# A change to a kernel

A Trainium2 kernel in raw Bass. Each change is traced through the code before it is run; then its result is given, and at the end why.

## The inputs

From the reference program:

~~~python
D_MODEL = 1024
BATCH = 1
SEQ = 256
DEPTH = 1
GRID_W = 64
CTX_LEN = 256
N_HEADS = 16
Q_RANK = 256
KV_RANK = 128
NOPE_DIM = 64
ROPE_DIM = 32
V_DIM = 64
ROPE_THETA = 10000.0
Q_BLOCK = 128
ATTN_SCALE = (NOPE_DIM + ROPE_DIM) ** -0.5
CONV_CH = D_MODEL
CONV_WIDTH = 31
CONV_HALF = CONV_WIDTH // 2
P_HEADS = 8
N_KEYS = 128
N_EXPERTS = N_KEYS * N_KEYS
P_DK = 256
P_TOPK = 16
P_CHUNK = 128
EPS = 1e-6
OFF_Q = 0
OFF_KV = Q_RANK
OFF_CONV = Q_RANK + KV_RANK + ROPE_DIM
OFF_GATE = OFF_CONV + 2 * CONV_CH
N_IN = OFF_GATE + 2 * D_MODEL
CHUNK = 64
QBLOCK = 128
SB_HEADS = 8
SB_HEAD_DIM = 64
SB_WIDTH = SB_HEADS * SB_HEAD_DIM
HG_HEADS = 8
HG_KDIM = 64
HG_VDIM = 64
HG_WIDTH = HG_HEADS * HG_KDIM
HG_VWIDTH = HG_HEADS * HG_VDIM
N_BRANCHES = 2
N_GROUPS = 4
EXPERTS_PER_GROUP = 4
N_EXPERTS_2 = N_GROUPS * EXPERTS_PER_GROUP
TOP_K_INNER = 2
D_EXPERT = 512
IN_COLS = 3 * SB_WIDTH + 2 * HG_WIDTH + 2 * HG_VWIDTH + N_BRANCHES * D_MODEL
_drawn_inputs = setup_inputs
def setup_inputs(seed=0):
    out = dict(first_inputs(seed))
    for name, value in second_inputs(seed + 1).items():
        if name != "x":
            out[name + "_2"] = value
    return out
def setup_inputs(seed=0):
    import zlib
    import numpy as np
    out = dict(_drawn_inputs(seed))
    spreads = {}
    factors = {'q_norm_g': 8.0,
     'kv_norm_g': 3.707,
     'conv_b': 2.738,
     'conv_ln_g': 2.699,
     'conv_ln_b': 5.574,
     'ln1_g_2': 3.234,
     'hg_norm_g_2': 15.208,
     'hg_lb_logits_2': 6.24,
     'b_router_expert_2': 59.312,
     'final_g_2': 7.487,
     'ln2_g_2': 8.0,
     'b_router_group_2': 8.0}
    for name, (base, spread) in spreads.items():
        noise = np.random.default_rng([zlib.crc32(name.encode()), seed]).standard_normal(out[name].shape)
        drawn = base * np.exp(spread * noise) if base else spread * noise
        out[name] = __import__('jax').numpy.asarray(drawn.astype(out[name].dtype))
    for name, factor in factors.items():
        out[name] = (out[name] * factor).astype(out[name].dtype)
    return out
~~~

## The kernel

This version passes the check below. Parts that the changes do not touch are left out, as marked.

~~~python
from contextlib import ExitStack
import numpy as np
# ... lines 3 to 8 stand in the diff
ACT = mybir.ActivationFunctionType
AX = mybir.AxisListType
P = 128
D = 1024
T = 256
TT = T // P
K = D // P
EPS = 1e-6
SLOT = 4096
RING = 3
GRID_W = 64
HEADS, NOPE, ROPE, VD = 16, 64, 32, 64
# ... lines 21 to 24 left out
PH, TOPK, NKEYS = 8, 16, 128
EARLY = 36
MAIN = NKEYS - EARLY
SBH, SBD = 8, 64
# ... lines 29 to 31 left out
PAIRS = NEXP // 2
SEAT = 64
ROUNDS = T // SEAT
# ... lines 35 to 41 left out
    VEC[_name] = (_at, _n)
    _at += _n
NVEC = _at
# ... lines 45 to 51 stand in the diff
STATS = ["x", "ctx", "q", "kv", "mean", "var", "x1", "x2", "xb", "hg0", "hg1", "x3", "x4"]
def attention_order():
    n_units = HEADS * TT
# ... lines 55 to 79 left out
def tile_plan():
    readers, first = [], {}
    def add(name, n, reader):
        first[name] = len(readers)
# ... lines 84 to 86 left out
    for kind, n in first_order():
# ... lines 88 to 93 left out
    at = {}
    for kind, n in attention_order():
# ... lines 96 to 105 left out
    for kind, n in second_order():
# ... lines 107 to 118 left out
    return readers, first, at
def build(nc, w, out):
    readers, TILE, ATT = tile_plan()
    order = attention_order()
    with ExitStack() as ctx:
        def sb(name, shape, dt=F32):
# ... lines 125 to 135 stand in the diff
        mod = sb("mod", [P, 48, 2])
        cT = sb("cT", [P, K, 2])
        cS = sb("cS", [P, K, 2])
        gx = sb("gx", [P, 4, K])
        lbv = sb("lbv", [P, 6, 4])
        row_max, row_bias, row_sum, row_inv = (sb(n, [P, 32]) for n in ("row_max", "row_bias", "row_sum", "row_inv"))
        gate_sum = sb("gate_sum", [P, TT * PH])
        psD = [ctx.enter_context(nc.psum_tensor(f"psD{i}", [P, 512], F32)) for i in range(4)]
        psY = ctx.enter_context(nc.psum_tensor("psY", [P, 2048], F32))
        ident, ones, iota = cst[:, 0:128], cst[:, 128:256], cst[:, 256:384]
# ... lines 146 to 149 left out
        def ar(at, *shape):
            n = int(np.prod(shape))
            v = arena[:, at:at + n]
            if len(shape) == 2:
                v = v.rearrange("p (a b) -> p a b", a=shape[0])
            if len(shape) == 3:
                v = v.rearrange("p (a b c) -> p a b c", a=shape[0], b=shape[1])
            return v
# ... lines 158 to 187 left out
        gate_all = ar(0, NKEYS, T)
        conv_w = pick[:].rearrange("p a t -> p (a t)")[:, 0:K * TAPS]
        xn = ar(14336, K, T)
        csq = ar(12288, K, T)
# ... lines 192 to 199 stand in the diff
        reset = ar(1280, 1024)
        sq2 = ar(2304, K, T)
        qs, ks, vs = ar(4352, 4, T), ar(5376, 4, T), ar(6400, TT, 512)
# ... lines 203 to 231 left out
        w_loaded = [sem(f"w_loaded{i}") for i in range(RING)]
        w_used = sem("w_used")
# ... lines 234 to 257 left out
        x_ready = sem("x_ready")
        qp_ready, sc_ready = sem("qp_ready"), sem("sc_ready")
        dmax_ready, gexp_ready, idx_ready = sem("dmax_ready"), sem("gexp_ready"), sem("idx_ready")
        chosen_ready, pick_ready = sem("chosen_ready"), sem("pick_ready")
        a_ready, b_ready, gb_done, gate_copied = sem("a_ready"), sem("b_ready"), sem("gb_done"), sem("gate_copied")
# ... lines 263 to 269 stand in the diff
        dl_ready, el_ready, xl_ready = sem("dl_ready"), sem("el_ready"), sem("xl_ready")
        zabs, sp_ready, nk_ready, arg_ready, a_exp, a_masked = (
            sem("zabs"), sem("sp_ready"), sem("nk_ready"), sem("arg_ready"), sem("a_exp"), sem("a_masked"))
# ... lines 273 to 279 left out
            sem("hidT_done"), sem("hidT_ready"), sem("hotT_done"), sem("hotT_ready"))
        yrow_act, yrow_dve, scattered = sem("yrow_act"), sem("yrow_dve"), sem("scattered")
# ... lines 282 to 288 stand in the diff
                if idx >= RING:
                    sp.wait_ge(w_used, idx - RING + 1)
                sp.dma_start(ring[idx % RING][:, 0:n], src).then_inc(w_loaded[idx % RING], 16)
            for i in range(4):
                load(STREAM["mod1"] + i, w["w_mod"][i])
            load(STREAM["w_in"], w["w_in"][0])
            for i in range(8):
                load(STREAM["glu_gate_mod2"] + 2 * i, w["w_in"][1 + 4 * (i % 2) + i // 2])
                load(STREAM["glu_gate_mod2"] + 2 * i + 1, w["w_mod"][4 + i])
            load(STREAM["w_uq"], w["w_uq"])
            load(STREAM["w_ukv"], w["w_ukv"], 2048)
            for i in range(4):
                load(STREAM["merge"] + i, w["w_o" if i % 2 == 0 else "w_pw"][i // 2])
            for i in range(2):
                load(STREAM["w_out"] + i, w["w_out"][i])
# ... lines 304 to 319 stand in the diff
            load(STREAM["branch2"] + 1, w["w_bhg"])
            for i in range(2):
                load(STREAM["w_out2"] + i, w["w_out2"][i])
            used = (2, 2, 4, 4, 5, 6)
            def expert_load(j, src):
                sp.dma_start(mslot[j][:, 0:SLOT], src).then_inc(m_loaded[j], 16)
            for j in range(3):
                sp.wait_ge(w_used, MOE0 + j - RING + 1)
                expert_load(j, w["experts"][j])
            sp.wait_ge(x_ready, 32)
            for j in range(3, 6):
                expert_load(j, w["experts"][j])
            sp.wait_ge(rounds_ready, 1)
            turns = sp.value_load(rounds[0:1, 1:2], min_val=PAIRS, max_val=PAIRS * ROUNDS)
            with sp.Fori(1, turns) as n:
                for j in range(6):
                    sp.wait_ge(m_used, n * 6 + (used[j] - 6))
                    expert_load(j, w["experts"][bass.ds(n % PAIRS * 6 + j, 1)].rearrange("a p n -> (a p) n"))
            for half in range(2):
                lo = half * K // 2
                sp.wait_ge(out_ready, lo + K // 2)
                sp.dma_start(out[:, lo * T:(lo + K // 2) * T],
                             hT[:, lo:lo + K // 2, :].rearrange("p k t -> p (k t)")).then_inc(stored, 16)
            sp.wait_ge(stored, 32)
        @block.tensor
        def _(pe):
            def use(idx):
                pe.wait_ge(w_loaded[idx % RING], 16 * (idx // RING + 1))
                return ring[idx % RING]
# ... lines 349 to 353 left out
            def group(dst, pairs, frees=0, after=None):
                for i, (a, b) in enumerate(pairs):
                    if after:
                        pe.wait_ge(after[0], after[1] + i + 1)
                    last = nc.tensor.matmul(dst, a, b, start=(i == 0), stop=(i == len(pairs) - 1))
                    if i == 0 and frees:
                        last.then_inc(w_used, frees)
                return last
            def stat(name, lhs, parts, n=T, frees=0):
# ... lines 363 to 365 left out
                group(aux(i % 2)[:, 0:n], [(lhs, x) for x in parts], frees).then_inc(stat_ready, 1)
            def chunks(a):
                return [a[:, k, :] for k in range(a.shape[1])]
# ... lines 369 to 376 stand in the diff
                    last = nc.tensor.matmul(aux(i % 2)[:, 0:T], ones, parts[:, k, :], start=(k == 0), stop=(k == K - 1))
                    if k == 0 and frees:
                        last.then_inc(w_used, frees)
                last.then_inc(stat_ready, 1)
            def modulation(b, idx, frees):
                wt = use(idx)
# ... lines 383 to 385 left out
                for k in range(K):
                    at = 32 * (k % 4)
                    last = nc.tensor.matmul(ps[at:at + 2, :], cS[:, k, :], wt[:, k * 512:(k + 1) * 512],
                                            start=k < 4, stop=k >= 4)
                    if k == 0 and frees:
                        last.then_inc(w_used, frees)
                last.then_inc(mparts_ready, 1)
            def modulation_sums(n, b):
                ps = tile(n)
                for i in range(2):
                    pe.wait_ge(mparts_copied, b + i + 1)
                    for f in range(4):
                        at = 8 * i + 2 * f
# ... lines 399 to 402 left out
            def pair(n, wt, f, src, frees=0, after=None):
                ps = tile(n)
                group(ps[:, 0:T], proj(wt, f, src), frees, after)
                group(ps[:, T:2 * T], proj(wt, f + 1, src)).then_inc(tile_ready, 1)
# ... lines 407 to 424 left out
            for kind, n in first_order():
                at = STREAM["glu_gate_mod2"]
# ... lines 427 to 440 left out
            for m in range(8):
                ps = tile(TILE["q"] + m)
                group(ps[:, 0:T], proj(wt, 2 * m, cqn, 2048, 2), 1 if m == 0 else 0)
                group(ps[:, T:2 * T], proj(wt, 2 * m + 1, cqn, 2048, 2)).then_inc(tile_ready, 1)
            wt = use(STREAM["w_ukv"])
            pe.wait_ge(qkv_norm_ready, 3)
            for h in range(HEADS):
                ps = tile(TILE["k"] + h)
                group(ps[0:NOPE, :], [(wt[:, h * NOPE:(h + 1) * NOPE], ckvn)]).then_inc(tile_ready, 1)
            for n in range(8):
                ps = tile(TILE["v"] + n)
                group(ps[:, :], [(ckvn[:, (n // 2) * P:(n // 2 + 1) * P],
                                  wt[:, D + (n % 2) * 512:D + (n % 2 + 1) * 512])]).then_inc(tile_ready, 1)
# ... lines 454 to 457 left out
            for kind, n in order:
                if kind == "S":
                    h, t = divmod(n, TT)
                    ps = tile(ATT[kind, n])
                    group(ps[:, :], [(qT[0:96, h, t * P:(t + 1) * P], kT[0:96, h, :])]).then_inc(tile_ready, 1)
# ... lines 463 to 476 left out
                else:
                    ps = tile(ATT[kind, n])
                    pe.wait_ge(pt_copied, 2 * n + 2)
                    lo = VD * (n % 2)
# ... lines 481 to 484 left out
            for m in range(8):
# ... lines 486 to 489 left out
                group(ps[:, T:2 * T], proj(wc, m % 4, convz)).then_inc(tile_ready, 1)
# ... lines 491 to 511 left out
            pe.sem_inc(early_ready, 2)
            with pe.Fori(0, EARLY // 12) as it:
                for j in range(6):
                    slot = (E0 + j // 2) % RING
                    if j % 2 == 0:
                        pe.wait_ge(w_loaded[slot], it * 16 + 16 * ((E0 + j // 2) // RING + 1))
                    pe.wait_ge(early_ready, it * 6 + (j + 1))
                    for i in range(2):
                        at = (2 * (j % 2) + i) * D
# ... lines 521 to 524 left out
            pe.wait_ge(early_ready, EARLY // 2 + 2)
# ... lines 526 to 532 left out
            pe.sem_inc(early_gated, 4)
            pe.sem_inc(gb_done, 4)
            with pe.Fori(0, T // 16) as it:
                for j in range(4):
                    pe.wait_ge(a_ready, it * 4 + (j + 1))
                    pe.wait_ge(b_ready, it * 2 + (j // 2 + 1))
                    pe.wait_ge(gate_copied, it * 4 + (j + 1))
                    pe.wait_ge(early_gated, it * 4 + (j + 1))
                    for i in range(4):
# ... lines 542 to 591 stand in the diff
                pair(TILE["qks"] + m, wt, 2 * (m % 2), hT, 1 if m == 2 else 0, None if m else (h_part, K))
            def by_token(n, wt, t, frees):
                ps = tile(n)
                group(ps[:, :], [(hT[:, k, t * P:(t + 1) * P], wt[:, k * 512:(k + 1) * 512]) for k in range(K)],
                      frees).then_inc(tile_ready, 1)
            wt = use(STREAM["w_in2"] + 2)
# ... lines 598 to 601 left out
            for kind, n in second_order():
# ... lines 603 to 609 left out
                elif kind == "z":
                    lo, hp = SBD * (n % 2), n // 2
                    ps = tile(i)
                    group(ps[:, 0:T], [(ks[lo:lo + SBD, hp, 0:P], qs[lo:lo + SBD, hp, :])])
                    group(ps[:, T:3 * P], [(ks[lo:lo + SBD, hp, P:T], qs[lo:lo + SBD, hp, P:T])]).then_inc(tile_ready, 1)
# ... lines 615 to 622 left out
            for level in range(LEVELS + 1):
# ... lines 624 to 628 left out
                for i in range(4):
                    ps = tile(TILE[f"level{level}"] + i)
                    for j in range(4):
                        lo, hp, st = 64 * (i % 2), 2 * (i // 2) + j // 2, j % 2
# ... lines 633 to 640 left out
            for half in range(2):
                ps = tile(TILE["across"] + half)
                for j in range(4):
                    hp, lo = j, 64 * half
# ... lines 645 to 647 left out
            def values(n, v, s, hp):
                ps = tile(n)
                for j in range(2):
                    h, lo = 2 * hp + j, 64 * j
# ... lines 652 to 669 left out
            for m in range(8):
                ps = tile(TILE["merge2"] + m)
                group(ps[:, 0:T], proj(wa, m, ysb, D, 4), 1 if m == 0 else 0)
                group(ps[:, T:2 * T], proj(wc, m, ohg, D, 4)).then_inc(tile_ready, 1)
# ... lines 674 to 721 left out
            turns = pe.value_load(rounds[0:1, 1:2], min_val=PAIRS, max_val=PAIRS * ROUNDS)
# ... lines 723 to 766 left out
        def _(act):
# ... lines 768 to 772 left out
            def fn(dst, src, f, **kw):
                return nc.scalar.activation(dst, src, f, **kw)
# ... lines 775 to 844 left out
            for h in range(HEADS):
                ps = take(TILE["k"] + h)
                fn(kT[0:NOPE, h, :], ps[0:NOPE, :], ACT.Copy).then_inc(tile_free["act"], 1)
            act.wait_ge(tile_free["act"], readers[:TILE["k"] + HEADS].count("act"))
            act.sem_inc(k_ready, HEADS)
            for n in range(8):
                ps = take(TILE["v"] + n)
                fn(V[:, n // 2, (n % 2) * 512:(n % 2 + 1) * 512], ps[:, :], ACT.Copy).then_inc(tile_free["act"], 1)
            act.wait_ge(tile_free["act"], readers[:TILE["v"] + 8].count("act"))
            act.sem_inc(v_ready, 8)
            def turned(n):
# ... lines 856 to 859 left out
                fn(PT[:, h % 2, :, t * P:(t + 1) * P], aux(2 + n % 2).rearrange("p (j q) -> p j q", j=4),
                   ACT.Copy).then_inc(pt_copied, 1)
            n_units = HEADS * TT
            for n in range(n_units + 1):
                if n < n_units:
# ... lines 865 to 871 left out
                    act.sem_inc(tile_free["act"], 1)
# ... lines 873 to 888 left out
            for m in range(8):
                ps = take(TILE["pq"] + m)
                fn(flat(qpT[:, 2 * m:2 * m + 2, :]), ps[:, :], ACT.Copy).then_inc(tile_free["act"], 1)
            act.wait_ge(tile_free["act"], readers[:TILE["pq"] + 8].count("act"))
            act.sem_inc(qp_ready, 8)
            for n in range(8):
                t, g = divmod(n, 4)
                ps = take(TILE["scores"] + n)
                fn(sc[:, t, 4 * g:4 * g + 4, :].rearrange("p a b -> p (a b)"), ps[:, :],
                   ACT.Copy).then_inc(tile_free["act"], 1)
            act.wait_ge(tile_free["act"], readers[:TILE["scores"] + 8].count("act"))
            act.sem_inc(sc_ready, 1)
            for n in range(EARLY // 2):
                act.wait_ge(early_done, n + 1)
                fn(flat(gate_all[:, 2 * n:2 * n + 2, :]), psD[n % 2][:, :], ACT.Gelu).then_inc(early_ready, 1)
# ... lines 904 to 910 left out
            act.sem_inc(gate_copied, 4)
# ... lines 912 to 917 left out
            def gates_out(it, j):
                act.wait_ge(gb_done, it * 4 + (j + 5))
                fn(by_tok[:, bass.ds(it * 16 + 4 * j, 4), EARLY:],
                   psD[j].rearrange("p (t e) -> p t e", t=4)[:, :, EARLY:], ACT.Copy).then_inc(gate_copied, 1)
            one_hot(0, 0)
            one_hot(0, 1)
            with act.Fori(0, T // 16 - 1) as it:
                for j in range(4):
                    gates_out(it, j)
                    if j % 2:
                        one_hot(it + 1, j // 2)
# ... lines 929 to 940 stand in the diff
            act.dma_start(reset, w["reset"]).then_inc(in_cst2, 16)
            root()
            act.wait_ge(lb_ready, 1)
            fn(lbv[:, 3:5, :], lbv[:, 1:3, :], ACT.Exp).then_inc(lb_exp, 1)
            act.wait_ge(stat_ready, STATS.index("x2") + 1)
            square_x(sq2, 2 * K)
            root()
            for m in range(4):
                ps = take(TILE["qks"] + m)
                dst = (qs if m < 2 else ks)[:, 2 * (m % 2):2 * (m % 2) + 2, :]
                fn(flat(dst), ps[:, :], ACT.Copy, scale=SBD ** -0.5 if m < 2 else 1.0).then_inc(tile_free["act"], 1)
            act.wait_ge(tile_free["act"], readers[:TILE["qks"] + 4].count("act"))
            act.sem_inc(blk2["qks"], 4)
            for t in range(TT):
                ps = take(TILE["vs"] + t)
                fn(vs[:, t, :], ps[:, :], ACT.Copy).then_inc(tile_free["act"], 1)
            places = [(d, i) for d in (qh, fh, ih, gh) for i in range(2)]
            for kind, n in second_order():
                i = TILE[f"{kind}{n}"]
                if kind == "p":
                    ps = take(i)
                    if n // 2 == 2:
                        dst = ih[:, n % 2, :]
                    else:
                        d, j = places[n]
                        dst = flat(d[:, 2 * j:2 * j + 2, :])
                    fn(dst, ps[:, :], ACT.Copy).then_inc(tile_free["act"], 1)
# ... lines 968 to 981 left out
            act.sem_inc(blk2["ih"], 2)
# ... lines 983 to 988 left out
            for level in range(LEVELS + 1):
# ... lines 990 to 992 left out
                fn(flat(gates2[:, 2 * level:2 * level + 2, :]), ps[:, :], ACT.Copy).then_inc(tile_free["act"], 1)
# ... lines 994 to 996 left out
            for hp in range(4):
                ps = take(TILE["osb"] + hp)
                fn(ysb[:, hp, :], ps[:, 0:T], ACT.Copy).then_inc(tile_free["act"], 1)
            for hp in range(4):
                ps = take(TILE["ohg"] + hp)
                fn(ohg[:, hp, :], ps[:, 0:T], ACT.Copy).then_inc(tile_free["act"], 1)
            act.wait_ge(tile_free["act"], readers[:TILE["ohg"] + 4].count("act"))
            act.sem_inc(osb_ready, 4)
# ... lines 1005 to 1012 left out
            for n in range(4):
                ps = take(TILE["hrow"] + n)
                fn(hrow[:, n // 2, (n % 2) * 512:(n % 2 + 1) * 512], ps[:, :], ACT.Copy).then_inc(tile_free["act"], 1)
# ... lines 1016 to 1020 left out
            turns = act.value_load(rounds[0:1, 1:2], min_val=PAIRS, max_val=PAIRS * ROUNDS)
            def seated_out(half, count):
                act.wait_ge(seated_done, count)
                fn(flat(seated[:, 4 * half:4 * half + 4, :]), psD[0][:, :], ACT.Copy).then_inc(seated_ready, 1)
            seated_out(0, 1)
            seated_out(1, 2)
            with act.Fori(0, turns) as n:
                for side, bank in ((0, 1), (1, 3)):
                    act.wait_ge(gu_done, n * 2 + (side + 1))
                    fn(sgl[64:128, side, :], psD[bank][0:64, :], ACT.Silu).then_inc(silu_done, 1)
                seated_out(0, n * 2 + 3)
                act.wait_ge(hidT_done, n + 1)
                fn(flat(hidT), psD[2][:, :], ACT.Copy).then_inc(hidT_ready, 1)
                seated_out(1, n * 2 + 4)
                for side, bank in ((0, 1), (1, 3)):
                    act.wait_ge(down_done, n * 2 + (side + 1))
                    fn(yrow[64 * side:64 * (side + 1), 0:512], psD[bank][0:64, :], ACT.Copy).then_inc(yrow_act, 1)
# ... lines 1038 to 1040 left out
        def _(pool):
# ... lines 1042 to 1051 left out
            for j in range(2):
                src = krope[64:96, j * T:(j + 1) * T].rearrange("p (a t) -> p a t", a=1).broadcast_to([32, HEADS, T])
# ... lines 1054 to 1062 left out
        def _(dve):
# ... lines 1064 to 1075 left out
            tt, ts, stt = nc.vector.tensor_tensor, nc.vector.tensor_scalar, nc.vector.scalar_tensor_tensor
# ... lines 1077 to 1153 left out
            def head_out(h):
                ps = take(ATT["O", h])
                lo = VD * (h % 2)
# ... lines 1157 to 1191 left out
            for m in range(4):
# ... lines 1193 to 1198 left out
                dve.sem_inc(tile_free["dve"], 1)
            def normed(j, dst, gain, done, shift=None):
                r = rstd(j)
                if shift is None:
                    for k in range(K):
                        stt(dst[:, k, :], xT[:, k, :], gain(k), r, ALU.mult, ALU.mult).then_inc(done, 1)
                    return
                at = []
                for k in range(K + 1):
                    if k < K:
                        at.append(mark(stt(dst[:, k, :], xT[:, k, :], gain(k), r, ALU.mult, ALU.mult)))
                    if k:
                        dve.wait_ge(dve_step, at[k - 1])
                        ts(dst[:, k - 1, :], dst[:, k - 1, :], shift(k - 1), None, ALU.add).then_inc(done, 1)
# ... lines 1213 to 1223 left out
            for t in range(TT):
# ... lines 1225 to 1240 left out
                tt(gt, bt, bt[:, :, 0:1].broadcast_to([P, PH, TOPK]), ALU.subtract).then_inc(dmax_ready, 1)
# ... lines 1242 to 1272 left out
            dve.sem_inc(tile_free["dve"], 2)
# ... lines 1274 to 1284 left out
            dve.wait_ge(early_ready, EARLY // 2 + 2)
# ... lines 1286 to 1288 left out
            with dve.Fori(1, T // 16) as it:
# ... lines 1290 to 1292 left out
            for j in range(4):
                gate_early(T // 16 - 1, j)
# ... lines 1295 to 1310 stand in the diff
            mark(tt(d0, vcol("lb0", 0, 4), m0, ALU.subtract))
            seq(tt(d1, vcol("lb1", 0, 4), m0, ALU.subtract))
            dve.sem_inc(lb_ready, 1)
            dve.wait_ge(x_ready, 16)
            inverse("x2", D)
            normed(7, xT, lambda k: vcol("final_g", k), x_ready)
            dve.wait_ge(x_ready, 3 * K)
            inverse("xb", D)
            normed(8, hT, lambda k: vcol("ln1_g", k), h_part)
# ... lines 1320 to 1329 left out
            for kind, n in second_order():
                i = TILE.get(f"{kind}{n}")
                z = sbz[:, n % 2]
                if kind == "z":
# ... lines 1334 to 1336 left out
                    stt(z[:, 3, :], ps[:, 0:3 * P], 0.0, z[:, 1, :], ALU.max, ALU.add).then_inc(tile_free["dve"], 1)
                    dve.wait_ge(tile_free["dve"], readers[:i + 1].count("dve"))
                    tt(diagonal(z[:, 3, :]), diagonal(z[:, 3, :]), tri2, ALU.mult).then_inc(nk_ready, 1)
                elif kind == "l":
                    ps = take(i)
                    dve.wait_ge(dve_step, step[0])
                    tt(z[:, 4, :], z[:, 2, :], ps[:, 0:3 * P], ALU.subtract).then_inc(arg_ready, 1)
                    dve.wait_ge(arg_ready, n + 1)
                    dve.sem_inc(tile_free["dve"], 1)
# ... lines 1346 to 1359 left out
            def weights(level):
                if level >= 2:
                    dve.wait_ge(el_ready, level - 1)
                if level <= 6:
# ... lines 1364 to 1368 left out
                    tt(d[:, :, 1, :], v[:, :, 1, :], mid, ALU.subtract).then_inc(dl_ready, 1)
# ... lines 1370 to 1395 left out
            for level in range(8):
# ... lines 1397 to 1399 left out
                for i in range(4):
                    ps = take(TILE[f"level{level}"] + i).rearrange("p (h c q) -> p h c q", h=2, c=2)
                    h0 = 4 * (i // 2) + i % 2
                    dst = Sc[:, h0:h0 + 3:2, :].rearrange("p h (c q) -> p h c q", c=3)[:, :, 0:3:2, :]
# ... lines 1404 to 1515 left out
            nc.vector.memset(psY[:, :], 0.0).then_inc(y_zero, 1)
            dve.wait_ge(rounds_ready, 1)
            turns = dve.value_load(rounds[0:1, 1:2], min_val=PAIRS, max_val=PAIRS * ROUNDS)
            with dve.Fori(0, turns) as n:
# ... lines 1520 to 1529 left out
                nc.vector.tensor_copy(yrow[0:64, 512:D], psD[1][64:128, :]).then_inc(yrow_dve, 1)
                dve.wait_ge(hotT_done, n + 1)
                nc.vector.tensor_copy(hotT, psD[0][:, 0:T]).then_inc(hotT_ready, 1)
                dve.wait_ge(down_done, n * 2 + 2)
                nc.vector.tensor_copy(yrow[64:128, 512:D], psD[3][64:128, :]).then_inc(yrow_dve, 1)
            dve.wait_ge(scattered, turns)
            for k in range(K):
                tt(xT[:, k, :], psY[:, k * T:(k + 1) * T], xT[:, k, :], ALU.add).then_inc(x_ready, 1)
            dve.wait_ge(x_ready, 5 * K)
            inverse("x4", D)
            r = rstd(12)
            for k in range(K):
                stt(hT[:, k, :], xT[:, k, :], vcol("final_g2", k), r, ALU.mult, ALU.mult).then_inc(out_ready, 1)
# ... lines 1543 to 1547 left out
def constants():
# ... lines 1549 to 1552 left out
    axis, half, f = d // 16, d // 8 % 2, d % 8
# ... lines 1554 to 1569 left out
def pack(i):
# ... lines 1571 to 1578 left out
    g0 = c0 + 2 * D
    order = list(range(kv0 + KV_RANK)) + list(range(kv0 + 64, r0)) + list(range(r0, c0)) + list(r0 + swap)
    for m in range(K):
        order += list(range(c0 + m * P, c0 + (m + 1) * P)) + list(range(c0 + D + m * P, c0 + D + (m + 1) * P))
    order += list(range(g0, g0 + 2 * D))
    uq = []
    for h in range(HEADS):
        b = h * (NOPE + ROPE)
        uq += list(range(b, b + NOPE + ROPE)) + list(b + NOPE + swap)
# ... lines 1588 to 1596 stand in the diff
    for e in range(NEXP):
        p, side = divmod(e, 2)
        experts[p, 2 * side] = cols(a("w_exp_gate_2")[0, e])[0]
        experts[p, 2 * side + 1] = cols(a("w_exp_up_2")[0, e])[0]
        experts[p, 4 + side] = cols(a("w_exp_down_2")[0, e], D)[0]
    lb = a("hg_lb_logits_2")
    vec = np.concatenate([feat(v) for v in (
# ... lines 1604 to 1607 left out
    router = np.concatenate([a("w_router_group_2")[0], a("w_router_expert_2")[0]], 1)
    return {
# ... lines 1610 to 1612 left out
        "w_ukv": ukv,
        "w_o": cols(a("w_o_mla")[0]),
        "w_pw": cols(a("w_pw")[0]),
# ... lines 1616 to 1622 stand in the diff
        "w_out2": cols(a("w_out_2")[0]),
        "experts": experts.reshape(3 * NEXP, P, SLOT),
        "cT": np.stack([feat(c), feat(a("c_ctx"))], 2).reshape(P, 2 * K),
        "xT": x.T.reshape(K, P, T).transpose(1, 0, 2).reshape(P, K * T),
        "ctxT": ctx_in.T.reshape(K, P, T).transpose(1, 0, 2).reshape(P, K * T),
        "cst": cst, "vec": vec,
        "conv_w": a("conv_w")[0].T.reshape(K, P, TAPS).transpose(1, 0, 2).reshape(P, K * TAPS),
        "lmask": lmask, "cst2": cst2, "reset": reset,
        "w_router": router.reshape(K, P, 20).transpose(1, 0, 2).reshape(P, 160),
        "b_router": np.concatenate([a("b_router_group_2")[0], a("b_router_expert_2")[0]])[None],
# ... lines 1633 to 1645 left out
~~~

## The check

Each version is built for the chip and then run in the instruction-level simulator with its race detector on. The run must end, and the outputs must be finite and agree with the reference within bounds. A version can fail by a data race, a semaphore race, a deadlock, NaN or inf, wrong values, a read of memory that it has not written, or a refusal by the build. The simulator fills memory that was never written with NaN and refuses most reads of bytes that still belong to an earlier tile.

## Change 1, to the kernel above

~~~diff
--- before.py
+++ after.py
@@ -3,6 +3,7 @@
 import concourse.bass as bass
 from concourse import mybir
 F32 = mybir.dt.float32
+F32R = mybir.dt.float32r
 I32 = mybir.dt.int32
 U32 = mybir.dt.uint32
 ALU = mybir.AluOpType
@@ -45,7 +46,7 @@
 STREAM, BLOCKS = {}, 0
 for _name, _n in (("mod1", 4), ("w_in", 1), ("glu_gate_mod2", 16), ("w_uq", 1), ("w_ukv", 1),
                   ("merge", 4), ("w_out", 2), ("w_pq", 4), ("keys", 1), ("early_u", EARLY // 4),
-                  ("early_v", EARLY // 4), ("peer", MAIN // 2),
+                  ("early_v", EARLY // 4),
                   ("w_in2", 11), ("branch2", 2), ("w_out2", 2), ("moe", 48)):
     STREAM[_name] = BLOCKS
     BLOCKS += _n
@@ -125,11 +126,17 @@
             return ctx.enter_context(nc.sbuf_tensor(name, shape, dt))
         def sem(name):
             return ctx.enter_context(nc.semaphore(name))
-        ring = [sb(f"ring{i}", [P, SLOT]) for i in range(RING)]
-        xT = sb("xT", [P, K, T])
-        hT = sb("hT", [P, K, T])
+        def sb_both(name, shape):
+            with nc.sbuf_tensor(name, shape, F32) as plain:
+                pass
+            return plain, sb(name + "_r", shape, F32R)
+        ring, ring_r = zip(*(sb_both(f"ring{i}", [P, SLOT]) for i in range(RING)))
+        xh, xh_r = sb_both("xh", [P, 2, K, T])
+        work, work_r = sb_both("work", [P, 2048])
+        xT = xh[:, 0]
+        hT = xh[:, 1]
+        x_kept = nc.dram_tensor("x_kept", (P, K * T), F32, kind="Internal").ap()
         arena = sb("arena", [P, 32768])
-        work = sb("work", [P, 2048])
         cst = sb("cst", [P, 642])
         vec = sb("vec", [P, NVEC])
         pick = sb("pick", [P, 3, T])
@@ -192,8 +199,16 @@
         one_a = work[:, :].rearrange("p (b t e) -> p b t e", b=4, t=4)
         one_b = ring[(STREAM["early_v"] + 2) % RING][:, 0:2048].rearrange("p (b t e) -> p b t e", b=2, t=8)
         iota8 = iota.rearrange("p (a e) -> p a e", a=1).broadcast_to([P, 8, P])
-        gel = work[:, 0:512].rearrange("p (b t) -> p b t", b=2)
-        wgt = work[:, 512:1024].rearrange("p (b t) -> p b t", b=2)
+        h_hi, h_lo = xh_r[:, 0], xh_r[:, 1]
+        usum = work[:, 0:512].rearrange("p (b t) -> p b t", b=2)
+        gel = work[:, 512:1024].rearrange("p (b t) -> p b t", b=2)
+        wgt_hi, wgt_lo = (work_r[:, lo:lo + 512].rearrange("p (b t) -> p b t", b=2) for lo in (1024, 1536))
+        SPLIT0 = (STREAM["early_v"] + EARLY // 4) % RING
+        col_slot, col_lo = ([r[(SPLIT0 + i // 2) % RING][:, (i % 2) * 2 * D:(i % 2 + 1) * 2 * D] for i in range(4)]
+                            for r in (ring, ring_r))
+        hi_slot = ring_r[(SPLIT0 + 2) % RING]
+        u_hi, v_hi = ([hi_slot[:, (2 * i + j) * D:(2 * i + j + 1) * D] for j in range(2)] for i in range(2))
+        yT = ar(0, TT, D)
         lmask = ar(0, LEVELS, P).bitcast(U32)
         cst2 = ar(896, 3, P)
         tri_lt, tri_gt, blk64 = cst2[:, 0, :], cst2[:, 1, :], cst2[:, 2, :]
@@ -263,7 +278,14 @@
         y_zero = sem("y_zero")
         early_done, early_ready, early_gated = sem("early_done"), sem("early_ready"), sem("early_gated")
         b_diff, b_square = sem("b_diff"), sem("b_square")
-        u_done, gelu_done, wgt_done, v_done = sem("u_done"), sem("gelu_done"), sem("wgt_done"), sem("v_done")
+        usum_part = sem("usum_part")
+        u_done, usum_ready, gelu_done, v_done = sem("u_done"), sem("usum_ready"), sem("gelu_done"), sem("v_done")
+        wgt_ready, wgt_hi_ready, wgt_lo_ready = sem("wgt_ready"), sem("wgt_hi_ready"), sem("wgt_lo_ready")
+        u_hi_ready, u_lo_ready, v_hi_ready, v_lo_ready = (
+            sem("u_hi_ready"), sem("u_lo_ready"), sem("v_hi_ready"), sem("v_lo_ready"))
+        col_loaded = [sem(f"col_loaded{i}") for i in range(4)]
+        x_stored, x_back, h_hi_ready, h_split = sem("x_stored"), sem("x_back"), sem("h_hi_ready"), sem("h_split")
+        y_copied, y_turned = sem("y_copied"), sem("y_turned")
         blk2 = {n: sem("r2_" + n) for n in ("qks", "vs", "qh", "sig", "ih", "gh", "gates")}
         f_ready, lf_ready, hgsum_ready = sem("f_ready"), sem("lf_ready"), sem("hgsum_ready")
         lb_exp, lb_ready = sem("lb_exp"), sem("lb_ready")
@@ -282,7 +304,7 @@
         out_ready, stored = sem("out_ready"), sem("stored")
         block = ctx.enter_context(nc.Block())
         SH1, SC1, G1, SH2, SC2, G2 = (slice(K * i, K * (i + 1)) for i in range(6))
-        PEER0, MOE0 = STREAM["peer"], STREAM["moe"]
+        MOE0 = STREAM["moe"]
         @block.sync
         def _(sp):
             def load(idx, src, n=SLOT):
@@ -304,16 +326,28 @@
             for i in range(4):
                 load(STREAM["w_pq"] + i, w["w_pq"][i])
             load(STREAM["keys"], w["keys"], 2048)
-            for name, src in (("early_u", "early_u"), ("early_v", "early_v"), ("peer", "tables")):
-                at, n = STREAM[name], w[src].shape[0]
+            for name in ("early_u", "early_v"):
+                at, n = STREAM[name], w[name].shape[0]
+                if name == "early_v":
+                    sp.wait_ge(x_ready, K)
+                    sp.dma_start(x_kept, xT.rearrange("p k t -> p (k t)")).then_inc(x_stored, 16)
                 with sp.Fori(0, n // RING) as it:
                     for j in range(RING):
                         sp.wait_ge(w_used, it * RING + (at + j - RING + 1))
                         slot = (at + j) % RING
-                        sp.dma_start(ring[slot][:], w[src][bass.ds(it * RING + j, 1)]
+                        sp.dma_start(ring[slot][:], w[name][bass.ds(it * RING + j, 1)]
                                      .rearrange("a p n -> (a p) n")).then_inc(w_loaded[slot], 16)
-                for i in range(n - n % RING, n):
-                    load(at + i, w[src][i])
+            for c in range(4):
+                sp.wait_ge(w_used, STREAM["early_v"] + EARLY // 4 - 2 + c // 2)
+                sp.dma_start(col_slot[c], w["tables"][c]).then_inc(col_loaded[c], 16)
+            with sp.Fori(1, MAIN // 4) as it:
+                for c in range(4):
+                    sp.wait_ge(v_done, it * 4 + (c - 3))
+                    sp.dma_start(col_slot[c], w["tables"][bass.ds(it * 4 + c, 1)]
+                                 .rearrange("a p n -> (a p) n")).then_inc(col_loaded[c], 16)
+            sp.wait_ge(u_done, MAIN)
+            sp.dma_start(xT.rearrange("p k t -> p (k t)"), x_kept).then_inc(x_back, 16)
+            sp.wait_ge(v_done, MAIN)
             for i in range(11):
                 load(STREAM["w_in2"] + i, w["w_in2"][i])
             load(STREAM["branch2"], w["w_bsb"])
@@ -369,8 +403,6 @@
             def stat_x(name, parts, nth, frees=0):
                 i = STATS.index(name)
                 pe.wait_ge(stat_used, i - 1)
-                if name == "x2":
-                    pe.wait_ge(x_ready, K + 4)
                 for k in range(K):
                     if k % 2 == 0:
                         pe.wait_ge(sq_part, 4 * nth + k // 2 + 1)
@@ -542,50 +574,57 @@
                         last = nc.tensor.matmul(psD[j][:, i * P:(i + 1) * P], one_a[:, j, i, :],
                                                 one_b[:, j // 2, 4 * (j % 2) + i, :], start=True, stop=True)
                     last.then_inc(gb_done, 1)
-            def expert_u(wt, half, bank, frees):
-                group(psD[bank][:, 0:T], [(wt[:, half * D + k * P:half * D + (k + 1) * P], hT[:, k, :])
-                                          for k in range(K)], frees).then_inc(u_done, 1)
-            def expert_v(wt, half, buf):
-                for m in range(K):
-                    last = nc.tensor.matmul(psY[:, m * T:(m + 1) * T],
-                                            wt[:, (2 + half) * D + m * P:(2 + half) * D + (m + 1) * P],
-                                            wgt[:, buf, :], start=False, stop=False, skip_group_check=True)
+            def expert_u(n, c):
+                pe.wait_ge(u_lo_ready, n + 1)
+                bank, lo = psD[c % 2], col_lo[c]
+                for k in range(K):
+                    nc.tensor.matmul(bank[:, :], u_hi[c % 2][:, k * P:(k + 1) * P], xh_r[:, :, k, :],
+                                     start=(k == 0), stop=(k == K - 1), skip_group_check=True)
+                    last = nc.tensor.matmul(bank[:, 0:T], lo[:, k * P:(k + 1) * P], h_hi[:, k, :],
+                                            start=False, stop=(k == K - 1), skip_group_check=True)
+                last.then_inc(u_done, 1)
+            def expert_v(n, c):
+                pe.wait_ge(wgt_lo_ready, n + 1)
+                pe.wait_ge(v_lo_ready, n + 1)
+                v_lo = col_lo[c][:, D:2 * D]
+                for t in range(TT):
+                    for wgt, v in ((wgt_hi, v_hi[c % 2]), (wgt_hi, v_lo), (wgt_lo, v_hi[c % 2])):
+                        for h in range(2):
+                            last = nc.tensor.matmul(psY[:, t * D + h * 512:t * D + (h + 1) * 512],
+                                                    wgt[:, c % 2, t * P:(t + 1) * P], v[:, h * 512:(h + 1) * 512],
+                                                    start=False, stop=False, skip_group_check=True)
                 last.then_inc(v_done, 1)
             pe.wait_ge(y_zero, 1)
             pe.wait_ge(early_gated, T // 4 + 4)
-            V0 = STREAM["early_v"]
-            with pe.Fori(0, EARLY // 12) as it:
-                for j in range(12):
-                    slot = (V0 + j // 4) % RING
-                    if j % 4 == 0:
-                        pe.wait_ge(w_loaded[slot], it * 16 + 16 * ((V0 + j // 4) // RING + 1))
-                    for m in range(K):
-                        last = nc.tensor.matmul(psY[:, m * T:(m + 1) * T],
-                                                ring[slot][:, (j % 4) * D + m * P:(j % 4) * D + (m + 1) * P],
-                                                gate_all[:, bass.ds(it * 12 + j, 1), :].rearrange("p a t -> p (a t)"),
+            for c in range(EARLY):
+                wt = use(STREAM["early_v"] + c // 4)
+                for t in range(TT):
+                    for h in range(2):
+                        at = (c % 4) * D + h * 512
+                        last = nc.tensor.matmul(psY[:, t * D + h * 512:t * D + (h + 1) * 512],
+                                                gate_all[:, c, t * P:(t + 1) * P], wt[:, at:at + 512],
                                                 start=False, stop=False, skip_group_check=True)
-                        if j % 4 + m == 0:
+                        if c % 4 + t + h == 0:
                             last.then_inc(w_used, 1)
-            pe.sem_inc(v_done, 2)
-            wt = use(PEER0)
-            expert_u(wt, 0, 0, 0)
-            turns = (MAIN // 2 - 1) // RING
-            with pe.Fori(0, turns) as it:
-                for c in range(2 * RING):
-                    if c % 2:
-                        nxt = PEER0 + (c + 1) // 2
-                        pe.wait_ge(w_loaded[nxt % RING], it * 16 + 16 * (nxt // RING + 1))
-                    pe.wait_ge(gelu_done, it * 6 + (c + 2))
-                    expert_u(ring[(PEER0 + (c + 1) // 2) % RING], (c + 1) % 2, (c + 1) % 2, 1 - c % 2)
-                    pe.wait_ge(wgt_done, it * 6 + (c + 3))
-                    expert_v(ring[(PEER0 + c // 2) % RING], c % 2, c % 2)
-            last_slot = ring[(PEER0 + MAIN // 2 - 1) % RING]
-            pe.wait_ge(gelu_done, MAIN)
-            expert_u(last_slot, 1, 1, 1)
-            for c in range(MAIN - 2, MAIN):
-                pe.wait_ge(wgt_done, c + 3)
-                expert_v(last_slot, c % 2, c % 2)
-            stat_x("x2", sq2, 1, frees=1)
+            last.then_inc(w_used, 1)
+            pe.wait_ge(h_split, 1)
+            expert_u(0, 0)
+            with pe.Fori(0, MAIN // 4 - 1) as it:
+                for c in range(4):
+                    expert_u(it * 4 + (c + 1), (c + 1) % 4)
+                    expert_v(it * 4 + c, c)
+            for c in range(4):
+                if c < 3:
+                    expert_u(MAIN - 4 + c + 1, c + 1)
+                expert_v(MAIN - 4 + c, c)
+            pe.wait_ge(y_copied, 4)
+            for k in range(K):
+                for t in range(TT):
+                    at = (k % 2) * T + t * P
+                    last = nc.tensor.transpose(psD[k // 2][:, at:at + P], yT[:, t, k * P:(k + 1) * P], ident)
+                if k % 2:
+                    last.then_inc(y_turned, 1)
+            stat_x("x2", sq2, 1)
             stat_x("xb", sq2, 2)
             for m in range(4):
                 wt = use(STREAM["w_in2"] + m // 2)
@@ -929,12 +968,41 @@
             for j in range(4):
                 gates_out(T // 16 - 1, j)
             act.wait_ge(gate_copied, T // 4 + 4)
-            act.sem_inc(gelu_done, 2)
-            with act.Fori(0, MAIN // 2) as it:
-                for j in range(2):
-                    act.wait_ge(u_done, it * 2 + (j + 1))
-                    act.wait_ge(wgt_done, it * 2 + (j + 1))
-                    fn(gel[:, j, :], psD[j][:, 0:T], ACT.Gelu).then_inc(gelu_done, 1)
+            def u_split(c, dst, turn):
+                act.wait_ge(col_loaded[c], turn * 16 + 16)
+                fn(dst, col_slot[c][:, 0:D], ACT.Copy).then_inc(u_hi_ready, 1)
+            def v_split(c, dst, turn):
+                act.wait_ge(col_loaded[c], turn * 16 + 16)
+                fn(dst, col_slot[c][:, D:2 * D], ACT.Copy).then_inc(v_hi_ready, 1)
+            def u_next(it, c):
+                act.wait_ge(u_done, it * 4 + (c - 1))
+                u_split(c % 4, u_hi[c % 2], it + c // 4)
+            def v_next(it, c):
+                act.wait_ge(v_done, it * 4 + (c - 1))
+                v_split(c % 4, v_hi[c % 2], it + c // 4)
+            def expert_gelu(n, c):
+                act.wait_ge(u_done, n + 1)
+                fn(usum[:, c % 2, :], psD[c % 2][:, T:2 * T], ACT.Copy).then_inc(usum_part, 1)
+                act.wait_ge(usum_ready, n + 1)
+                fn(gel[:, c % 2, :], usum[:, c % 2, :], ACT.Gelu).then_inc(gelu_done, 1)
+            act.wait_ge(w_used, STREAM["early_v"] + EARLY // 4)
+            for c in range(2):
+                u_split(c, u_hi[c], 0)
+            v_split(0, v_hi[0], 0)
+            with act.Fori(0, MAIN // 4 - 1) as it:
+                for c in range(4):
+                    expert_gelu(it * 4 + c, c)
+                    u_next(it, c + 2)
+                    v_next(it, c + 1)
+            for c in range(4):
+                expert_gelu(MAIN - 4 + c, c)
+                if c < 2:
+                    u_next(MAIN // 4 - 1, c + 2)
+                if c < 3:
+                    v_next(MAIN // 4 - 1, c + 1)
+            act.wait_ge(v_done, MAIN)
+            for h in range(2):
+                fn(yT[:, 0, h * 512:(h + 1) * 512], psY[:, h * 512:(h + 1) * 512], ACT.Copy).then_inc(y_copied, 1)
             square_x(sq2, K)
             act.dma_start(arena[:, 0:896], w["lmask"].bitcast(F32)).then_inc(in_cst2, 16)
             act.dma_start(arena[:, 896:1280], w["cst2"]).then_inc(in_cst2, 16)
@@ -1295,16 +1363,49 @@
             dve.wait_ge(stat_used, STATS.index("x1") + 1)
             nc.vector.memset(psY[:, :], 0.0).then_inc(y_zero, 1)
             dve.wait_ge(gate_copied, T // 4 + 4)
-            dve.sem_inc(wgt_done, 2)
-            with dve.Fori(0, MAIN // 2) as it:
-                for j in range(2):
-                    dve.wait_ge(gelu_done, it * 2 + (j + 3))
-                    dve.wait_ge(v_done, it * 2 + (j + 1))
-                    tt(wgt[:, j, :], gel[:, j, :], gate_all[:, bass.ds(it * 2 + (EARLY + j), 1), :].rearrange("p a t -> p (a t)"),
-                       ALU.mult).then_inc(wgt_done, 1)
-            dve.wait_ge(v_done, MAIN + 2)
+            dve.wait_ge(x_stored, 16)
+            nc.vector.tensor_copy(h_hi, hT).then_inc(h_hi_ready, 1)
+            dve.wait_ge(h_hi_ready, 1)
+            tt(h_lo, hT, h_hi.bitcast(F32), ALU.subtract).then_inc(h_split, 1)
+            def u_rest(n, c):
+                dve.wait_ge(u_hi_ready, n + 1)
+                tt(col_lo[c][:, 0:D], col_slot[c][:, 0:D], u_hi[c % 2].bitcast(F32), ALU.subtract).then_inc(u_lo_ready, 1)
+            def v_rest(n, c):
+                dve.wait_ge(v_hi_ready, n + 1)
+                tt(col_lo[c][:, D:2 * D], col_slot[c][:, D:2 * D], v_hi[c % 2].bitcast(F32), ALU.subtract).then_inc(v_lo_ready, 1)
+            def column(n, c, gate):
+                dve.wait_ge(usum_part, n + 1)
+                tt(usum[:, c % 2, :], psD[c % 2][:, 0:T], usum[:, c % 2, :], ALU.add).then_inc(usum_ready, 1)
+                dve.wait_ge(gelu_done, n + 1)
+                g = gel[:, c % 2, :]
+                tt(g, g, gate.rearrange("p a t -> p (a t)"), ALU.mult).then_inc(wgt_ready, 1)
+                dve.wait_ge(wgt_ready, n + 1)
+                nc.vector.tensor_copy(wgt_hi[:, c % 2, :], g).then_inc(wgt_hi_ready, 1)
+                dve.wait_ge(wgt_hi_ready, n + 1)
+                tt(wgt_lo[:, c % 2, :], g, wgt_hi[:, c % 2, :].bitcast(F32), ALU.subtract).then_inc(wgt_lo_ready, 1)
+            for c in range(2):
+                u_rest(c, c)
+            v_rest(0, 0)
+            with dve.Fori(0, MAIN // 4 - 1) as it:
+                for c in range(4):
+                    column(it * 4 + c, c, gate_all[:, bass.ds(it * 4 + (EARLY + c), 1), :])
+                    u_rest(it * 4 + (c + 2), (c + 2) % 4)
+                    v_rest(it * 4 + (c + 1), (c + 1) % 4)
+            for c in range(4):
+                n = MAIN - 4 + c
+                column(n, c, gate_all[:, EARLY + n:EARLY + n + 1, :])
+                if c < 2:
+                    u_rest(n + 2, c + 2)
+                if c < 3:
+                    v_rest(n + 1, c + 1)
+            dve.wait_ge(v_done, MAIN)
+            for h in range(2):
+                nc.vector.tensor_copy(yT[:, 1, h * 512:(h + 1) * 512],
+                                      psY[:, D + h * 512:D + (h + 1) * 512]).then_inc(y_copied, 1)
+            dve.wait_ge(x_back, 16)
             for k in range(K):
-                stt(xT[:, k, :], psY[:, k * T:(k + 1) * T], mod[:, 40 + k, 0:1], xT[:, k, :],
+                dve.wait_ge(y_turned, k // 2 + 1)
+                stt(xT[:, k, :], psD[k // 2][:, (k % 2) * T:(k % 2 + 1) * T], mod[:, 40 + k, 0:1], xT[:, k, :],
                     ALU.mult, ALU.add).then_inc(x_ready, 1)
             m0, d0, d1 = lbv[:, 0, :], lbv[:, 1, :], lbv[:, 2, :]
             seq(tt(m0, vcol("lb0", 0, 4), vcol("lb1", 0, 4), ALU.max))
@@ -1588,9 +1689,7 @@
     ukv = a("w_ukv")[0].reshape(P, HEADS, 2, 64).transpose(0, 2, 1, 3).reshape(P, 2 * D)
     u = a("u_experts")[0].reshape(P, NKEYS, K, P).transpose(1, 3, 2, 0).reshape(NKEYS, P, D)
     v = a("v_experts")[0].reshape(P, NKEYS, D).transpose(1, 0, 2)
-    tables = np.empty((MAIN // 2, P, 4, D), np.float32)
-    tables[:, :, 0:2] = u[EARLY:].reshape(MAIN // 2, 2, P, D).transpose(0, 2, 1, 3)
-    tables[:, :, 2:4] = v[EARLY:].reshape(MAIN // 2, 2, P, D).transpose(0, 2, 1, 3)
+    tables = np.concatenate([u[EARLY:], v[EARLY:]], 2)
     early_u, early_v = (x[:EARLY].reshape(EARLY // 4, 4, P, D).transpose(0, 2, 1, 3).reshape(EARLY // 4, P, SLOT)
                         for x in (u, v))
     experts = np.empty((PAIRS, 6, P, SLOT), np.float32)
@@ -1616,7 +1715,7 @@
         "w_out": cols(a("w_out")[0]),
         "w_pq": cols(a("w_pq")[0]),
         "keys": a("sub_keys")[0].reshape(16, NKEYS, P).transpose(2, 0, 1).reshape(P, 2048),
-        "early_u": early_u, "early_v": early_v, "tables": tables.reshape(MAIN // 2, P, SLOT),
+        "early_u": early_u, "early_v": early_v, "tables": tables,
         "w_in2": cols(a("w_in_2")[0]),
         "w_bsb": cols(a("w_branch_sb_2")[0], D)[0],
         "w_bhg": cols(a("w_branch_hg_2")[0], D)[0],
~~~

### Trace

1. Hunks in order.
- Adds `F32R` and drops `peer` from `STREAM`.
- `sb_both` gives `ring`, `xh` and `work` a plain and an `F32R` handle. `xT` and `hT` become halves of `xh`, and `x_kept` is DRAM.
- New views: `usum`, `gel`, `wgt_hi/lo` in `work`; `col_slot`, `col_lo`, `hi_slot` in the ring; `yT` in the arena.
- About eighteen more semaphores.
- Sync: stores `xT`, streams columns, restores `xT`.
- `stat_x` loses a wait.
- PE: split matmuls on psD[0..1], token-major psY, transposes into psD[0..3].
- ACT: hi copies, Gelu, half of the psY evacuation. DVE: lo parts, weights, the other half.
- Host: `tables` becomes (92, 128, 2048).

2. Aliasing and space. `with nc.sbuf_tensor(name, shape, F32) as plain: pass` frees the tensor, then `name + "_r"` of equal size is allocated at once, so both handles should name the same bytes. Totals stay at 3×16 KiB + 16 KiB + 8 KiB. All accesses are by address, so ordering must hold across both names.

3. Stream numbers. `early_u` is 34–42, `early_v` 43–51, `w_in2` 52–62, `moe` 67. `SPLIT0` = 52 % 3 = 1, so columns 0,1 sit in ring 1, columns 2,3 in ring 2, and `hi_slot` is ring 0. The first matmul of an `early_u` or `early_v` block raises `w_used` to the block's number, so value i means that blocks below i are finished.
- Do column loads overwrite live `early_v` blocks? Columns 0,1 wait 43+9-2 = 50, past block 49 in ring 1. Columns 2,3 wait 51, past block 50 in ring 2.
- `hi_slot` held block 51; ACT waits 52, supplied by the extra `last.then_inc(w_used, 1)`.
- `use(52)` waits `w_loaded[1]` at 288 = 18 loads. Ring 1 got 1, 4, …, 49 (17) plus 52, as column loads count elsewhere.
- `stat_x` loses `frees=1`, but `w_used` is already 52, and block 53 adds one at `m == 2`. The counts agree.

4. `xT` parking. Sync waits `x_ready` K, stores, and raises `x_stored`. DVE waits 16 before `tensor_copy(h_hi, hT)`, which covers xT's bytes, then waits `h_hi_ready` before writing `h_lo` over `hT`. Could ACT still be squaring the old xT? DVE has waited for the x1 statistic. Could PE still read `hT` for `early_u`? DVE has waited `early_ready` and `gate_copied`. The return DMA waits `u_done` 92, after the last read of `xh_r`. The chain u_done ← h_split ← x_stored also orders the DRAM read behind the DRAM write. DVE waits `x_back` 16 before the residual.

5. Column ring. Table n goes to slot n % 4. Sync trip `it` = 1, c = 0 waits `v_done` 1, so column 0 is finished; the last, `it` = 22, c = 3, waits 88 and reads table 91 of 92. ACT's turn arithmetic: `u_next(21, 4)` means column 0, turn 22, waiting 368 = 23 loads; one preload plus 22 trips gives 23.

6. Hi buffers. `u_split` for n+2 reuses `u_hi[n%2]` and waits `u_done` n+1; PE's u(n) had itself waited `u_lo_ready` n+1, so DVE's read is finished too. `v_split` for n+1 waits `v_done` n, so v(n-1), the earlier tenant, is done. Lo parts are written in place only after `u_hi_ready` or `v_hi_ready`, when ACT has finished reading those bytes; u and v halves are disjoint. A `tensor_tensor` has no two-port mode, so same-position overwriting is safe.

7. Is psD[n%2] overwritten early? u(n+2) waits only `u_lo_ready` n+3. DVE issues `u_rest(n+2)` after `column(n)`, which waited `gelu_done` n+1, and Gelu waited `usum_ready` n+1. Both readers of the bank are therefore finished. Within the bank, ACT reads first and DVE reads after `usum_part`, so no collision arises. By the Trainium skill's PSUM page, two engines on one bank collide even when both only read; here they are serialized.

8. `work` reuse. `wgt_hi[n%2]` is rewritten in `column(n)`, whose only direct waits on another engine are on ACT. ACT reached gelu(n) after `v_next` for n waited `v_done` n-1, so v(n-2) is complete. In the tail, column 91 follows the wait for 90, covering v(89). `usum` and `gel` inherit the same chain. The old `one_a` was read by earlier PE work.

9. Deadlock? PE runs u(n+1), v(n); ACT runs gelu(n), u-hi(n+2), v-hi(n+1); DVE runs column(n), u-lo(n+2), v-lo(n+1). PE's u(n+1) needs DVE's trip n-1. ACT's v-hi(n+1) needs v(n-1), which needs column(n-1) and v-lo(n-1). u-hi(n+2) needs v(n-2) through its load. Every arrow points backwards. First trip: `u_next(0, 2)` waits 1 and `v_next(0, 1)` waits 0. It closes.

10. Arithmetic. `bank[:, :]` gets u_hi·h_hi and u_hi·h_lo side by side; the lo matmul adds u_lo·h_hi to the first half. The only `start` is at k = 0 across the whole bank, so no later clear loses sums. ACT plus DVE add the halves; only lo·lo is dropped. v uses the analogous three products. psY is memset to zero and never uses start, the trn2 idiom that the PSUM page gives. Each output stays in one bank of 512. Early columns use gate as stationary and v as moving, both fp32, to the same token-major layout. The moving `xh_r[:, :, k, :]` has 2×256 elements against 512 outputs: counts agree, though whether the builder wants equal ranks is not printed.

11. Evacuation. ACT and DVE write `yT` after `v_done` 92 from separate banks; `yT` covers gate columns 0–7, no longer read. PE waits `y_copied` 4, all four increments. The four fp32 transposes per bank land at (k%2)·256 + t·128 and nothing accumulates. DVE waits `y_turned` k//2+1, so its bank is complete.
- Does ACT's `lmask` DMA overwrite `yT` before the transposes finish? It follows `square_x(sq2, K)`, whose body is left out; squaring x2 needs `x_ready` 16, which follows `y_turned` 4. `sq2` at 2304 clears `yT`'s 2048.
- The removed `x_ready` K+4 protected psY from the x2 statistic; `y_copied` 4 now does. The next psD writes wait `h_part`, downstream of DVE's reads.

12. Left-out lines: how `mslot` is built from the ring, now a tuple and with MOE0 % 3 changed, and the body of `square_x`. The verdict does not rest on them.

13. No printed line shows a fault. The riskiest access is the reuse of psD[n%2] by u(n+2), closed by `dve.wait_ge(gelu_done, n + 1)` ahead of `u_rest`; the parked `xT` is closed by `dve.wait_ge(x_stored, 16)` and `sp.wait_ge(u_done, MAIN)`. The forecast is a pass, with residual doubt about the builder's treatment of the aliased handles and the three-dimensional moving operand.

Verdict before the run: it passes the check (chance of passing: 80 in 100).

### Result

The version passed the check.

## Why change 1 passed

A near version was refused by the build:

~~~text
AssertionError: tensor_tensor: in0 and in1 cannot both be in PSUM; an instruction reads at most one non-scalar input from PSUM (copy one to SBUF first)
  line 1735, in kernel: build(nc, args, out)
  line 1122, in build: @block.vector
  line 1385, in _: column(it * 4 + c, c, gate_all[:, bass.ds(it * 4 + (EARLY + c), 1), :])
  line 1372, in column: tt(usum[:, c % 2, :], psD[c % 2][:, 0:T], psD[c % 2][:, T:2 * T], ALU.add).then_inc(usum_ready, 1)
~~~

From that version to this one (the hunks that bear on the fault; 4 others are left out):

~~~diff
--- before.py
+++ after.py
@@ -274,4 +279,5 @@
         early_done, early_ready, early_gated = sem("early_done"), sem("early_ready"), sem("early_gated")
         b_diff, b_square = sem("b_diff"), sem("b_square")
+        usum_part = sem("usum_part")
         u_done, usum_ready, gelu_done, v_done = sem("u_done"), sem("usum_ready"), sem("gelu_done"), sem("v_done")
         wgt_ready, wgt_hi_ready, wgt_lo_ready = sem("wgt_ready"), sem("wgt_hi_ready"), sem("wgt_lo_ready")
@@ -976,4 +982,6 @@
                 v_split(c % 4, v_hi[c % 2], it + c // 4)
             def expert_gelu(n, c):
+                act.wait_ge(u_done, n + 1)
+                fn(usum[:, c % 2, :], psD[c % 2][:, T:2 * T], ACT.Copy).then_inc(usum_part, 1)
                 act.wait_ge(usum_ready, n + 1)
                 fn(gel[:, c % 2, :], usum[:, c % 2, :], ACT.Gelu).then_inc(gelu_done, 1)
@@ -1362,13 +1370,11 @@
             def u_rest(n, c):
                 dve.wait_ge(u_hi_ready, n + 1)
-                a = col_slot[c][:, 0:D]
-                tt(a.bitcast(F32R), a, u_hi[c % 2].bitcast(F32), ALU.subtract).then_inc(u_lo_ready, 1)
+                tt(col_lo[c][:, 0:D], col_slot[c][:, 0:D], u_hi[c % 2].bitcast(F32), ALU.subtract).then_inc(u_lo_ready, 1)
             def v_rest(n, c):
                 dve.wait_ge(v_hi_ready, n + 1)
-                a = col_slot[c][:, D:2 * D]
-                tt(a.bitcast(F32R), a, v_hi[c % 2].bitcast(F32), ALU.subtract).then_inc(v_lo_ready, 1)
+                tt(col_lo[c][:, D:2 * D], col_slot[c][:, D:2 * D], v_hi[c % 2].bitcast(F32), ALU.subtract).then_inc(v_lo_ready, 1)
             def column(n, c, gate):
-                dve.wait_ge(u_done, n + 1)
-                tt(usum[:, c % 2, :], psD[c % 2][:, 0:T], psD[c % 2][:, T:2 * T], ALU.add).then_inc(usum_ready, 1)
+                dve.wait_ge(usum_part, n + 1)
+                tt(usum[:, c % 2, :], psD[c % 2][:, 0:T], usum[:, c % 2, :], ALU.add).then_inc(usum_ready, 1)
                 dve.wait_ge(gelu_done, n + 1)
                 g = gel[:, c % 2, :]
~~~

The place where this could most easily have broken is the sum of the two halves of the score bank. `expert_u` leaves u_hi·h_hi plus u_lo·h_hi in columns 0 to 255 of `psD[c % 2]` and u_hi·h_lo in columns 256 to 511, so the sum has two PSUM sources.

The near version added them in one instruction, `tt(usum[:, c % 2, :], psD[c % 2][:, 0:T], psD[c % 2][:, T:2 * T], ALU.add)`, and the build refused it: "in0 and in1 cannot both be in PSUM". The message states the rule, and the Trainium skill's PSUM page states it too: a VectorE instruction takes at most one tensor input from PSUM, and on the chip a second one reads as zeros without an error.

In this version ScalarE first runs `fn(usum[:, c % 2, :], psD[c % 2][:, T:2 * T], ACT.Copy).then_inc(usum_part, 1)`. VectorE waits `usum_part` at n + 1 and adds `psD[c % 2][:, 0:T]` to `usum` in SBUF. That wait also keeps the two engines' reads of one bank apart.

The near diff also replaces `.bitcast(F32R)` views by `F32R` views such as `col_lo[c][:, 0:D]`. The message says nothing about those lines; whether they alone would have failed is not run.

The trace in hindsight. The forecast was right. Step 7 comes nearest to the deciding place: it quotes no operand rule but orders ScalarE's read before VectorE's through `usum_part`. Step 10's "ACT plus DVE add the halves" describes the legal form without testing how many inputs lie in PSUM, which is what the near version failed on. Recounted: `early_v` starts at 43, `w_in2` at 52, `SPLIT0` is 1, and ring 1 has 18 loads, giving 288. The pass settles, for build and simulator, the doubts about the aliased handles in step 2 and the moving operand `xh_r[:, :, k, :]` in step 10. Step 11 leaned on the unprinted body of `square_x`, and step 12 left `mslot` open.

To carry over. When a change splits a matmul result across one PSUM bank and sums the parts on VectorE, count the tensor inputs of that instruction that lie in PSUM: at most one may, and one cure, taken here, is to copy the other to SBUF first, with a wait on the copy.
